# A change to a kernel

A Trainium2 kernel in Tile. Each change is traced through the code before it is run; then its result is given, and at the end why.

## The reference

~~~python
import jax, jax.numpy as jnp
from jax import lax
import numpy as np
D_MODEL = 1024
BATCH = 1
SEQ = 1024
DEPTH = 1
CHUNK = 64
N_META = 16
D_MIX = D_MODEL
D_ATTN = D_MIX // 2
HEAD_DIM = 64
N_HEADS = D_ATTN // HEAD_DIM
D_POOL = D_MIX - D_ATTN
POOL_WINDOWS = (2, 4, 8, 16)
N_POOL_GROUPS = len(POOL_WINDOWS)
POOL_GROUP_DIM = D_POOL // N_POOL_GROUPS
D_IN = 3 * D_ATTN + N_HEADS + D_POOL
D_FF = ((8 * D_MODEL + 3 * 256 - 1) // (3 * 256)) * 256
Q_BLOCK = 128
EPS = 1e-6
kernel_name = "hymba_fox_poolformer_block"
def _rmsnorm(x, w):
    x32 = x.astype(jnp.float32)
    y = x32 * lax.rsqrt(jnp.mean(x32 * x32, axis=-1, keepdims=True) + EPS)
    return (y * w.astype(jnp.float32)).astype(x.dtype)
def _forgetting_attention(q, k, v, cum_logf):
    L = q.shape[2]
    scale = HEAD_DIM ** -0.5
    outs = []
    for q0 in range(0, L, Q_BLOCK):
        q1 = min(q0 + Q_BLOCK, L)
        qb = q[:, :, q0:q1]
        kp = k[:, :, :q1]
        vp = v[:, :, :q1]
        s = jnp.einsum("bhqd,bhkd->bhqk", qb, kp).astype(jnp.float32) * scale
        s = s + (cum_logf[:, :, q0:q1, None] - cum_logf[:, :, None, :q1])
        t_idx = jnp.arange(q0, q1)[:, None]
        s_idx = jnp.arange(q1)[None, :]
        s = jnp.where(s_idx <= t_idx, s, -jnp.inf)
        p = jax.nn.softmax(s, axis=-1).astype(v.dtype)
        outs.append(jnp.einsum("bhqk,bhkd->bhqd", p, vp))
    return jnp.concatenate(outs, axis=2)
def _trailing_mean_minus_self(u, window):
    L = u.shape[1]
    cs = jnp.concatenate([jnp.zeros_like(u[:, :1]), jnp.cumsum(u, axis=1)], axis=1)
    t = jnp.arange(L)
    lo = jnp.maximum(t + 1 - window, 0)
    total = cs[:, 1:] - cs[:, lo]
    count = (t + 1 - lo).astype(jnp.float32)[None, :, None]
    return total / count - u
def _layer(h, norm1_w, w_in, b_fgate, q_norm_w, k_norm_w, w_pool, pool_scale,
           w_out, norm2_w, w_gate, w_up, w_down):
    B, L, _ = h.shape
    n1 = _rmsnorm(h, norm1_w)
    proj = n1 @ w_in.astype(h.dtype)
    q, k, v, fg, u = jnp.split(
        proj, [D_ATTN, 2 * D_ATTN, 3 * D_ATTN, 3 * D_ATTN + N_HEADS], axis=-1)
    q = _rmsnorm(q.reshape(B, L, N_HEADS, HEAD_DIM), q_norm_w).transpose(0, 2, 1, 3)
    k = _rmsnorm(k.reshape(B, L, N_HEADS, HEAD_DIM), k_norm_w).transpose(0, 2, 1, 3)
    v = v.reshape(B, L, N_HEADS, HEAD_DIM).transpose(0, 2, 1, 3)
    log_f = jax.nn.log_sigmoid((fg + b_fgate.astype(fg.dtype)).astype(jnp.float32))
    cum_logf = jnp.cumsum(log_f.transpose(0, 2, 1), axis=-1)
    a_out = _forgetting_attention(q, k, v, cum_logf)
    a_out = a_out.transpose(0, 2, 1, 3).reshape(B, L, D_ATTN)
    u32 = u.astype(jnp.float32)
    pooled = jnp.stack(
        [_trailing_mean_minus_self(u32[..., g * POOL_GROUP_DIM:(g + 1) * POOL_GROUP_DIM], w)
         for g, w in enumerate(POOL_WINDOWS)], axis=2).astype(h.dtype)
    p_out = jnp.einsum("blgc,gcd->blgd", pooled, w_pool.astype(h.dtype)).reshape(B, L, D_POOL)
    p_out = p_out * pool_scale.astype(h.dtype)
    mix = jnp.concatenate([a_out, p_out], axis=-1) @ w_out.astype(h.dtype)
    h = h + mix
    n2 = _rmsnorm(h, norm2_w)
    ffn = (jax.nn.silu(n2 @ w_gate.astype(h.dtype)) * (n2 @ w_up.astype(h.dtype))) @ w_down.astype(h.dtype)
    return h + ffn
def setup_inputs(seed: int = 0) -> dict:
    key = jax.random.key(seed)
    ks = jax.random.split(key, 16)
    x = jax.random.normal(ks[0], (BATCH, SEQ, D_MODEL), jnp.float32)
    meta_tokens = jax.random.normal(ks[1], (N_META, D_MODEL), jnp.float32)
    norm1_w = 1.0 + 0.05 * jax.random.normal(ks[2], (DEPTH, D_MODEL), jnp.float32)
    w_in = jax.random.normal(ks[3], (DEPTH, D_MODEL, D_IN), jnp.float32) * D_MODEL ** -0.5
    w_in = w_in.at[:, :, 3 * D_ATTN:3 * D_ATTN + N_HEADS].multiply(0.1)
    b_fgate = 2.0 + 2.0 * jax.random.uniform(ks[4], (DEPTH, N_HEADS), jnp.float32)
    q_norm_w = 1.0 + 0.05 * jax.random.normal(ks[5], (DEPTH, HEAD_DIM), jnp.float32)
    k_norm_w = 1.0 + 0.05 * jax.random.normal(ks[6], (DEPTH, HEAD_DIM), jnp.float32)
    w_pool = jax.random.normal(ks[7], (DEPTH, N_POOL_GROUPS, POOL_GROUP_DIM, POOL_GROUP_DIM),
                               jnp.float32) * POOL_GROUP_DIM ** -0.5
    pool_scale = 1.0 + 0.1 * jax.random.normal(ks[8], (DEPTH, D_POOL), jnp.float32)
    w_out = jax.random.normal(ks[9], (DEPTH, D_MIX, D_MODEL), jnp.float32) * D_MIX ** -0.5
    norm2_w = 1.0 + 0.05 * jax.random.normal(ks[10], (DEPTH, D_MODEL), jnp.float32)
    w_gate = jax.random.normal(ks[11], (DEPTH, D_MODEL, D_FF), jnp.float32) * D_MODEL ** -0.5
    w_up = jax.random.normal(ks[12], (DEPTH, D_MODEL, D_FF), jnp.float32) * D_MODEL ** -0.5
    w_down = jax.random.normal(ks[13], (DEPTH, D_FF, D_MODEL), jnp.float32) * D_FF ** -0.5
    return {"x": x, "meta_tokens": meta_tokens, "norm1_w": norm1_w, "w_in": w_in,
            "b_fgate": b_fgate, "q_norm_w": q_norm_w, "k_norm_w": k_norm_w,
            "w_pool": w_pool, "pool_scale": pool_scale, "w_out": w_out,
            "norm2_w": norm2_w, "w_gate": w_gate, "w_up": w_up, "w_down": w_down}
def reference(x, meta_tokens, norm1_w, w_in, b_fgate, q_norm_w, k_norm_w, w_pool,
              pool_scale, w_out, norm2_w, w_gate, w_up, w_down):
    B = x.shape[0]
    meta = jnp.broadcast_to(meta_tokens.astype(x.dtype)[None], (B, N_META, D_MODEL))
    h = jnp.concatenate([meta, x], axis=1)
    for layer in range(DEPTH):
        h = _layer(h, norm1_w[layer], w_in[layer], b_fgate[layer], q_norm_w[layer],
                   k_norm_w[layer], w_pool[layer], pool_scale[layer], w_out[layer],
                   norm2_w[layer], w_gate[layer], w_up[layer], w_down[layer])
    return h[:, N_META:]
_drawn_inputs = setup_inputs
def setup_inputs(seed=0):
    import zlib
    import numpy as np
    out = dict(_drawn_inputs(seed))
    spreads = {}
    factors = {'q_norm_w': 6.835, 'k_norm_w': 6.639}
    for name, (base, spread) in spreads.items():
        noise = np.random.default_rng([zlib.crc32(name.encode()), seed]).standard_normal(out[name].shape)
        drawn = base * np.exp(spread * noise) if base else spread * noise
        out[name] = __import__('jax').numpy.asarray(drawn.astype(out[name].dtype))
    for name, factor in factors.items():
        out[name] = (out[name] * factor).astype(out[name].dtype)
    return out
~~~

## The kernel

This version passes the check below. Parts that the changes do not touch are left out, as marked.

~~~python
from contextlib import ExitStack
import concourse.bass as bass
import concourse.tile as tile
from concourse import mybir
from concourse._compat import with_exitstack
FT = mybir.dt.float32
FR = mybir.dt.float32r
AF = mybir.ActivationFunctionType
OP = mybir.AluOpType
AX = mybir.AxisListType
D = 1024
KT = D // 128
META = 16
SEQ = 1024
L = META + SEQ
NH = 8
HD = 64
NP = NH // 2
FF = 2816
NF = FF // 128
ST = 9
EPS = 1e-6
BIG = 1e30
# ... lines 24 to 37 stand in the diff
        return f"{s}_{cnt[0]}"
    def ut(cols, dt=FT, s="u"):
        return U.tile([128, cols], dt, tag="u", bufs=NU, padded_shape=None, name=nm(s))
    def hs(cols, dt=FT, s="h"):
        return U.tile([128, cols], dt, tag="hs", bufs=NHS, name=nm(s))
    def ps(s="ps"):
        return PSP.tile([128, 512], FT, tag="ps", name=nm(s))
    def const(shape, dt, s):
        return U.tile(shape, dt, name=s, bufs=1)
    def f(ap):
        return ap.bitcast(FT)
    mm = nc.tensor.matmul
    V, A, G = nc.vector, nc.scalar, nc.gpsimd
    def table(i):
        A.add_instruction(mybir.InstLoadActFuncSet(name=nc.get_next_instruction_name(), engine=mybir.EngineType.Activation,
                                                   act_func_set_id=i, ins=[], outs=[]))
    onesf = const([128, 128], FT, "onesf")
    G.memset(onesf, 1.0)
    identf = hs(128, FT, "identf")
    G.affine_select(identf, onesf, pattern=[[1, 128]], compare_op=OP.is_equal, fill=0.0, base=0, channel_multiplier=-1)
    ident = const([128, 128], FR, "ident")
    V.tensor_copy(ident, identf)
    ones = const([128, 128], FR, "ones")
    V.tensor_copy(ones, onesf)
    tri = const([128, 128], FT, "tri")
    G.affine_select(tri, onesf, pattern=[[1, 128]], compare_op=OP.is_ge, fill=0.0, base=0, channel_multiplier=-1)
    bones = const([128, 128], FR, "bones")
# ... lines 65 to 73 stand in the diff
    sel = const([16, 8], FT, "sel")
    V.tensor_copy(sel, onesf[:16, :8])
    G.affine_select(sel, sel, pattern=[[1, 8]], compare_op=OP.is_equal, fill=0.0, base=0, channel_multiplier=-1)
    sel2 = hs(8, FT, "sel2")
    G.affine_select(sel2[:16], onesf[:16, :8], pattern=[[1, 8]], compare_op=OP.is_equal, fill=0.0, base=8, channel_multiplier=-1)
    V.tensor_add(sel, sel, sel2[:16])
    n1 = const([128, KT], FT, "n1")
    n2 = const([128, KT], FT, "n2")
    qw = const([128, 1], FT, "qw")
    kw = const([128, 1], FT, "kw")
# ... lines 84 to 86 left out
    def split_w(stage, cols, mk, he, le):
        h, l = mk(cols, FR, "wh"), mk(cols, FR, "wl")
        if he is A:
            A.activation(h, stage, AF.Copy)
        else:
            he.tensor_copy(h, stage)
        le.tensor_tensor(l, stage, f(h), op=OP.subtract)
        return h, l
    def load(src, cols, mk, eng=None):
        t = mk(cols, FT, "wst")
        (eng or nc.sync).dma_start(t, src)
        return t
    def aux(cols, dt=FT, s="ax"):
        return U.tile([128, cols], dt, tag="aux", bufs=NAUX, name=nm(s))
    def rsqrt_newton(g, t, tmp, e1=None):
        (e1 or V).tensor_tensor(tmp, t, g, op=OP.mult)
        V.scalar_tensor_tensor(tmp, tmp, -0.5, g, op0=OP.mult, op1=OP.mult)
        V.scalar_tensor_tensor(g, tmp, 1.5, g, op0=OP.add, op1=OP.mult)
    table(6)
    xh, xl = [], []
# ... lines 107 to 109 left out
    k0_ps = [ps("k0") for _ in CH3]
# ... lines 111 to 117 left out
    for k in range(KT):
        xs = ut(L, FT, "xs")
# ... lines 120 to 143 left out
        W = slice(128 * k, 128 * k + 128)
# ... lines 145 to 158 left out
    V.tensor_scalar(kw, kw, 8.0, None, op0=OP.mult)
# ... lines 160 to 162 left out
    v32 = [ut(1024, FT, "v32") for _ in range(5)]
    rcol = const([128, ST], FT, "rcol")
    def v_mm(j):
        sz = min(128, L - 128 * j)
        T = slice(128 * j, 128 * j + sz)
        p = ps("v")
        for k in range(KT):
            vh, vl = wv[k // 2]
            W = slice(512 * (k % 2), 512 * (k % 2) + 512)
            mm(p[:sz], xh[k][:, T], vh[:, W], start=k == 0, stop=False)
            mm(p[:sz], xh[k][:, T], vl[:, W], start=False, stop=False)
            mm(p[:sz], xl[k][:, T], vh[:, W], start=False, stop=k == KT - 1)
        return p
    def v_evac(j, p):
        sz = min(128, L - 128 * j)
        A.activation(v32[j // 2][:sz, 512 * (j % 2):512 * (j % 2) + 512], p[:sz], AF.Copy, scale=rcol[:sz, j:j + 1])
    vp = v_mm(0)
    acch, accl = split_w(sqacc, L, ut, A, V)
    rb = ut(L, FT, "rb")
    qrow = ut(L, FT, "qrow")
    pc = ps()
    for j in range(ST):
        sz = min(128, L - 128 * j)
# ... lines 186 to 190 left out
    pc2 = pc[:, :2 * ST].rearrange("p (j e) -> p j e", e=2)
    V.tensor_scalar(qcol[:, 0:8], pc2[:, 0:8, 0], 1.0 / D, EPS, op0=OP.mult, op1=OP.add)
    V.tensor_scalar(qcol[:16, 8:9], pc2[:16, 8:9, 0], 1.0 / D, EPS, op0=OP.mult, op1=OP.add)
    A.activation(rcol, qcol, AF.Ln)
    A.activation(rcol, rcol, AF.Exp, scale=-0.5)
    rsqrt_newton(rcol, qcol, rtmp)
    for c, (o, n) in enumerate(CH3):
        p = ps()
        mm(p[:, :n], ones, acch[:, o:o + n], start=True, stop=False)
        mm(p[:, :n], ones, accl[:, o:o + n], start=False, stop=True)
# ... lines 201 to 210 stand in the diff
        A.activation(s, p[:, :n], AF.Square)
        V.tensor_tensor(l, s, f(h), op=OP.subtract)
        def rest():
            p2 = ps("ss")
            mm(p2[:, :n], bones, h, start=True, stop=False)
            mm(p2[:, :n], bones, l, start=False, stop=True)
            t, g, s2 = hs(n, FT, "t"), hs(n, FT, "g"), hs(n, FT, "s2")
# ... lines 218 to 235 stand in the diff
        for j in range(ST):
            sz = min(128, L - 128 * j)
            mm(pz[:sz, 8 * j:8 * j + 8], fgT[:16, 128 * j:128 * j + sz], sel, start=True, stop=True)
        z = hs(72, FT, "z")
        z3 = z.rearrange("p (j h) -> p j h", h=8)
        V.memset(z, 0.0)
        pz3 = pz[:, :72].rearrange("p (j h) -> p j h", h=8)
        V.tensor_tensor(z3[:, 0:8], pz3[:, 0:8], rcol[:, 0:8, None].to_broadcast([128, 8, 8]), op=OP.mult)
        V.tensor_tensor(z3[:16, 8:9], pz3[:16, 8:9], rcol[:16, 8:9, None].to_broadcast([16, 1, 8]), op=OP.mult)
        V.tensor_tensor(z3, z3, bfg[:, None, :].to_broadcast([128, ST, 8]), op=OP.add)
        mn, d = hs(72, FT, "mn"), hs(72, FT, "d")
        V.tensor_scalar(mn, z, 0.0, None, op0=OP.min)
        V.scalar_tensor_tensor(d, mn, 2.0, z, op0=OP.mult, op1=OP.subtract)
        A.activation(d, d, AF.Exp)
        table(5)
        A.activation(d, d, AF.Ln, bias=1.0)
        table(6)
        lf = hs(72, FT, "lf")
        V.tensor_tensor(lf, mn, d, op=OP.subtract)
        yield
        pl, pt = ps("cl"), ps("ct")
# ... lines 257 to 271 left out
        V.scalar_tensor_tensor(ka4[:, :, :, 1:2], c3[:, :, :, None], -1.0, f(ka4)[:, :, :, 0:1], op0=OP.mult, op1=OP.subtract)
        yield
        pk = None
        for j in range(ST):
            sz = min(128, L - 128 * j)
            if j % 4 == 0:
                pk = ps("kt")
            o = 128 * (j % 4)
            nc.tensor.transpose(pk.bitcast(FR)[:32, o:o + sz], kaf[:sz, 32 * j:32 * j + 32], ident[:sz, :sz])
# ... lines 281 to 286 stand in the diff
        v_evac(j - 1, vp)
        vp = vn
        next(gt, None)
        if j == 2:
            A.activation(rb, qrow, AF.Ln)
            A.activation(rb, rb, AF.Exp, scale=-0.5)
# ... lines 293 to 300 stand in the diff
        for k in range(KT):
            W = slice(128 * k, 128 * k + 128)
            mm(p[:, :n], wh[:, W], xh[k][:, o:o + n], start=k == 0, stop=False)
# ... lines 304 to 310 stand in the diff
            w = 1 << i
            lo = 2 * w - 1
# ... lines 313 to 341 stand in the diff
    wps = aux(512, FT, "wps")
# ... lines 343 to 350 stand in the diff
            S = slice(512 * b, 512 * b + 512)
            p = ps("pm")
            mm(p, wph[:, W], ph[:, S], start=True, stop=False)
            mm(p, wpl[:, W], ph[:, S], start=False, stop=False)
            mm(p, wph[:, W], pl[:, S], start=False, stop=True)
            A.activation(h[:, S], p, AF.Copy, scale=psc[:, g:g + 1])
            V.scalar_tensor_tensor(l[:, S], p, psc[:, g:g + 1], f(h)[:, S], op0=OP.mult, op1=OP.subtract)
# ... lines 358 to 410 stand in the diff
        V.tensor_copy(t[:, :, 64:66], onesf[:, 0:8].rearrange("p (a e) -> p a e", e=2))
    heads = {}
    def stack(h):
        q, k = q32[h // 2], k32[h // 2]
# ... lines 415 to 442 stand in the diff
        mp = U.tile([128, 4, 3], FT, tag="mp", bufs=3, name=nm("mp"))
        mparts[h, b] = mp
        G.memset(mp, -3e38)
        steps = []
        for a in range(4):
            i = 4 * b + a
            T = slice(128 * i, 128 * i + 128)
            Ls = META + 128 * (i + 1)
            nch = -(-Ls // 512)
            sizes = {1: [Ls], 2: [Ls // 2] * 2, 3: [348, 346, 346]}[nch]
            o = 0
            for c, n in enumerate(sizes):
                def step(T=T, o=o, n=n, a=a, c=c, last=c == nch - 1):
                    p = ps("s")
                    mm(p[:, :n], Q1[:, T], K1[:, o:o + n], start=True, stop=False)
                    mm(p[:, :n], Q2[0:66, T], K2[0:66, o:o + n], start=False, stop=True)
                    if last:
                        V.tensor_tensor_reduce(p[:, :n], p[:, :n], maskB[:, 512 - n:], 1.0, -3e38, OP.add, OP.max,
                                               accum_out=mp[:, a, c:c + 1])
                    else:
                        V.tensor_reduce(mp[:, a, c:c + 1], p[:, :n], op=OP.max, axis=AX.X)
                steps.append(step)
                o += n
        return steps
    mcount = [0]
    def mt(h, b):
        Q2 = heads[h][1]
        mc = Mc[mcount[0] % 2]
        mcount[0] += 1
        mx = U.tile([128, 4], FT, tag="mx", bufs=3, name=nm("mx"))
        V.tensor_reduce(mx, mparts[h, b], op=OP.max, axis=AX.X)
        V.tensor_scalar(mc[:, :, 66:67], mx[:, :, None], -1.0, None, op0=OP.mult)
        V.scalar_tensor_tensor(mc[:, :, 67:68], mx[:, :, None], -1.0, f(mc)[:, :, 66:67], op0=OP.mult, op1=OP.subtract)
        def fin():
            p = ps("mt")
            for a in range(4):
                nc.tensor.transpose(p.bitcast(FR)[:68, 128 * a:128 * a + 128], mc[:, a, :], ident)
            A.activation(Q2[64:68, 512 * b:512 * b + 512], p[64:68], AF.Copy)
        return fin
    a32 = {}
# ... lines 483 to 580 stand in the diff
    def gu_prep(ft, up):
        s = load((w_up if up else w_g)[ft].rearrange("p k f -> p (k f)"), 1024, aux)
        return split_w(s, 1024, ut, A, G)
    def c_prep(m):
        s = hs(256, FT, "wos")
        nc.sync.dma_start(s, w_out[m, :, 2:4, :].rearrange("p k f -> p (k f)"))
        return split_w(s, 256, hs, A, V)
    wst[0, 0], wst[0, 1] = gu_prep(0, 0), gu_prep(0, 1)
    fill(99)
    g0 = [[ps("gu") for b in range(2)] for u in range(2)]
    def gu0_mm(k):
        W = slice(128 * k, 128 * k + 128)
        for u in range(2):
            wh, wl = wst[0, u]
            for b in range(2):
                S = slice(512 * b, 512 * b + 512)
                p = g0[u][b]
                mm(p, wh[:, W], hwh[k][:, S], start=k == 0, stop=False)
                mm(p, wl[:, W], hwh[k][:, S], start=False, stop=False)
                mm(p, wh[:, W], hwl[k][:, S], start=False, stop=k == KT - 1)
    wc = c_prep(0)
    for m in range(KT):
        wn = c_prep(m + 1) if m + 1 < KT else None
# ... lines 604 to 610 stand in the diff
            V.scalar_tensor_tensor(l[:, S], h2[m][:, S], n2[:, m:m + 1], f(h)[:, S], op0=OP.mult, op1=OP.subtract)
            A.activation(sq[:, S], h2[m][:, S], AF.Square)
        if m == 0:
            acc2 = sq
        else:
            G.tensor_tensor(acc2, acc2, sq, op=OP.add)
        hwh.append(h)
        hwl.append(l)
        if m >= 2:
            gu0_mm(m - 2)
        wc = wn
# ... lines 622 to 635 left out
        A.activation(g, g, AF.Exp, scale=-0.5)
        tmp = ut(SEQ, FT, "tm2")
        rsqrt_newton(g, t, tmp)
    def gu_mm(w, b):
        wh, wl = w
        S = slice(512 * b, 512 * b + 512)
        p = ps("gu")
        for k in range(KT):
            W = slice(128 * k, 128 * k + 128)
# ... lines 645 to 648 left out
    hid = {}
# ... lines 650 to 659 left out
    def up_evac(ft, pu, ts):
        h, l = ut(SEQ, FR, "hh"), ut(SEQ, FR, "hl")
        for b in range(2):
            S = slice(512 * b, 512 * b + 512)
            t = ts[b]
            V.tensor_tensor(t, pu[b], t, op=OP.mult)
            A.activation(h[:, S], t, AF.Copy)
            V.tensor_tensor(l[:, S], t, f(h)[:, S], op=OP.subtract)
        hid[ft] = (h, l)
    def prep_d(fs, m):
        n = 128 * len(fs)
        s = load(w_d[m, :, fs[0]:fs[-1] + 1, :].rearrange("p k f -> p (k f)"), n, hs)
# ... lines 672 to 696 stand in the diff
    up_evac(0, g0[1], gate_evac(0, g0[0]))
    ci = 0
    for ft in range(1, NF):
        pg = pg1 if ft == 1 else [gu_mm(wst[ft, 0], b) for b in range(2)]
        if ft + 1 < NF:
            wst[ft + 1, 0] = gu_prep(ft + 1, 0)
        ts = gate_evac(ft, pg)
        down_now = ci < len(chunks) and ft == chunks[ci][-1] + 1
# ... lines 705 to 711 stand in the diff
            down(chunks[ci], ci == len(chunks) - 1)
            ci += 1
    while ci < len(chunks):
        down(chunks[ci], ci == len(chunks) - 1)
        ci += 1
def kernel(**inputs):
    import numpy as np
    import concourse.bacc as _bacc
# ... lines 720 to 723 left out
    hT = np.concatenate([a["meta_tokens"], a["x"][0]], axis=0).T.reshape(KT, 128, L).transpose(1, 0, 2)
    w_in = a["w_in"][0]
    q, k = cols(w_in[:, 0:512], 4), cols(w_in[:, 512:1024], 4)
    w_qk = np.stack([q, k], axis=1).reshape(8, 128, KT, 128)
# ... lines 728 to 747 left out
    for name, x in arrays.items():
        x = np.ascontiguousarray(x)
        feed[f"in_{name}"] = x
        args.append(nc.dram_tensor(f"in_{name}", x.shape, mybir.dt.from_np(x.dtype), kind="ExternalInput").ap())
    args.append(nc.dram_tensor("outT", (KT, 128, SEQ), FT, kind="ExternalOutput").ap())
# ... lines 753 to 757 left out
~~~

## The check

Each version is built for the chip and then run in the instruction-level simulator with its race detector on. The run must end, and the outputs must be finite and agree with the reference within bounds. A version can fail by a data race, a semaphore race, a deadlock, NaN or inf, wrong values, a read of memory that it has not written, or a refusal by the build. The simulator fills memory that was never written with NaN and refuses most reads of bytes that still belong to an earlier tile. Tile gives a tile its slot at its first write; tiles of one tag take their slots in the order in which the code first writes them, while other ready work may be reordered; a deadlock over slots is found when the kernel is built.

## Change 1, to the kernel above

~~~diff
--- before.py
+++ after.py
@@ -24,14 +24,17 @@
 CH3 = ((0, 348), (348, 346), (694, 346))
 CHQ = ((16, 512), (528, 512))
 FCH = 3
-LA = 2
+LA = 3
+MAXN = {0: (2, 0, 0), 1: (2, 2, 2, 2, 2, 1, 1)}
+SUBV = 3
+FILL = [0] * 8 + [14 / 40] * 8
 @with_exitstack
 def block_kernel(ctx, tc, hT, n1w, w_f, w_v, w_u, w_qk, b_f, qnw, knw, w_pool, pscale, w_out, n2w, w_g, w_up, w_d, outT):
     nc = tc.nc
     U = ctx.enter_context(tc.tile_pool(name="U", bufs=1))
     PSP = ctx.enter_context(tc.tile_pool(name="PSP", bufs=8, space=bass.MemoryType.PSUM))
     ctx.enter_context(tc.manual_schedule())
-    NU, NHS, NAUX = 40, 9, 4
+    NU, NHS, NAUX = 40, 12, 3
     cnt = [0]
     def nm(s):
         cnt[0] += 1
@@ -65,9 +68,11 @@
     G.memset(f(bones), 0.0)
     for i in range(2):
         V.tensor_copy(bones[64 * i:64 * i + 64, 64 * i:64 * i + 64], onesf[64 * i:64 * i + 64, 0:64])
-    maskA = const([128, 128], FT, "maskA")
-    G.memset(maskA, 0.0)
-    G.affine_select(maskA, maskA, pattern=[[1, 128]], compare_op=OP.is_ge, fill=-BIG, base=0, channel_multiplier=-1)
+    maskA = const([128, 128], FR, "maskA")
+    maskf = hs(128, FT, "maskf")
+    G.memset(maskf, 0.0)
+    G.affine_select(maskf, maskf, pattern=[[1, 128]], compare_op=OP.is_ge, fill=-BIG, base=0, channel_multiplier=-1)
+    V.tensor_copy(maskA, maskf)
     maskB = const([128, 512], FT, "maskB")
     G.memset(maskB, 0.0)
     G.affine_select(maskB[:, 384:], maskB[:, 384:], pattern=[[-1, 128]], compare_op=OP.is_ge, fill=-BIG, base=0, channel_multiplier=1)
@@ -201,10 +206,6 @@
         V.tensor_scalar(qrow[:, o:o + n], p[:, :n], 1.0 / D, EPS, op0=OP.mult, op1=OP.add)
     q32, k32 = [None] * NP, [None] * NP
     later = []
-    def run_later():
-        for g in later:
-            g()
-        later.clear()
     def qk_evac(p, n, cols, w, out):
         h, l, s = hs(n, FR, "sqh"), hs(n, FR, "sql"), hs(n, FT, "sq")
         A.activation(h, p[:, :n], AF.Square)
@@ -218,18 +219,24 @@
             V.scalar_tensor_tensor(t, qrow[:, cols], 64.0 * EPS, p2[:, :n], op0=OP.mult, op1=OP.add)
             A.activation(g, t, AF.Ln)
             A.activation(g, g, AF.Exp, scale=-0.5)
-            rsqrt_newton(g, t, s2, G)
-            V.scalar_tensor_tensor(out, p[:, :n], w, g, op0=OP.mult, op1=OP.mult)
+            G.tensor_tensor(s2, t, g, op=OP.mult)
+            def last():
+                V.scalar_tensor_tensor(s2, s2, -0.5, g, op0=OP.mult, op1=OP.mult)
+                V.scalar_tensor_tensor(g, s2, 1.5, g, op0=OP.add, op1=OP.mult)
+                V.scalar_tensor_tensor(out, p[:, :n], w, g, op0=OP.mult, op1=OP.mult)
+            later.append(last)
         later.append(rest)
+    def run_later(now):
+        for g in now:
+            g()
     k32[0] = ut(L, FT, "k32")
     for (o, n), p in zip(CH3, k0_ps):
         qk_evac(p, n, slice(o, o + n), kw, k32[0][:, o:o + n])
-        g = later.pop()
-        vn = v_mm(1) if o == 0 else None
-        if vn is not None:
-            v_evac(0, vp)
-            vp = vn
-        g()
+    vn = v_mm(1)
+    v_evac(0, vp)
+    vp = vn
+    now, later[:] = later[:], []
+    run_later(now)
     KAT = []
     def gates():
         pz = ps("z")
@@ -281,6 +288,11 @@
             if j % 4 == 3 or j == ST - 1:
                 A.activation(KAT[0][:32, 512 * (j // 4):512 * (j // 4) + o + sz], pk[:32, :o + sz], AF.Copy)
         yield
+    order = [("q", 0)] + [(c, i) for i in range(1, NP) for c in "kq"] + [("u", g) for g in (3, 2, 1, 0)]
+    staged = []
+    def load_w(x):
+        c, i = order[x]
+        return load((w_u[i] if c == "u" else w_qk[2 * i + (c == "k")]).rearrange("p k f -> p (k f)"), 1024, aux)
     gt = gates()
     for j in range(2, ST):
         vn = v_mm(j)
@@ -293,8 +305,10 @@
             rtm = ut(L, FT, "rtm")
             rsqrt_newton(rb, qrow, rtm)
         if j == 6:
-            ws = load(w_qk[0].rearrange("p k f -> p (k f)"), 1024, aux)
-            wcur = split_w(ws, 1024, ut, A, V)
+            staged.append(load_w(0))
+        if j == 7:
+            staged.append(load_w(1))
+            wcur = split_w(staged.pop(0), 1024, ut, A, V)
     def proj_mm(w, o, n):
         wh, wl = w
         p = ps("pj")
@@ -304,7 +318,7 @@
             mm(p[:, :n], wl[:, W], xh[k][:, o:o + n], start=False, stop=False)
             mm(p[:, :n], wh[:, W], xl[k][:, o:o + n], start=False, stop=k == KT - 1)
         return p
-    pooled = [None] * 4
+    pooled, late_u, psplit = [None] * 4, [], {}
     def pool(g, u):
         src = u
         for i in range(g + 1):
@@ -313,29 +327,49 @@
             dst = ut(L, FT, "uw")
             G.tensor_tensor(dst[:, lo:], src[:, lo:], src[:, lo - w:L - w], op=OP.add)
             src = dst
-        V.scalar_tensor_tensor(u[:, META:], src[:, META:], 1.0 / (2 << g), u[:, META:], op0=OP.mult, op1=OP.subtract)
         pooled[g] = u[:, META:]
-    order = [("q", 0)] + [(c, i) for i in range(1, NP) for c in "kq"] + [("u", g) for g in (3, 2, 1, 0)]
-    def src_of(c, i):
-        return w_u[i] if c == "u" else w_qk[2 * i + (c == "k")]
+        def last():
+            V.scalar_tensor_tensor(pooled[g], src[:, META:], 1.0 / (2 << g), pooled[g], op0=OP.mult, op1=OP.subtract)
+        late_u.append(last)
     v_evac(ST - 1, vp)
     for x, (c, i) in enumerate(order):
-        if x + 1 < len(order):
-            ws = load(src_of(*order[x + 1]).rearrange("p k f -> p (k f)"), 1024, aux)
-            wnext = split_w(ws, 1024, ut, A, V)
+        if x + 2 < len(order):
+            staged.append(load_w(x + 2))
         if c == "u":
             t = ut(L, FT, "u")
         else:
             t = ut(L if c == "k" else SEQ, FT, c + "32")
             (k32 if c == "k" else q32)[i] = t
+        if x + 1 == len(order):
+            pb = [ps("pj") for _ in CH3]
+            for k in range(KT):
+                W = slice(128 * k, 128 * k + 128)
+                for p, (o, n) in zip(pb, CH3):
+                    mm(p[:, :n], wcur[0][:, W], xh[k][:, o:o + n], start=k == 0, stop=False)
+                    mm(p[:, :n], wcur[1][:, W], xh[k][:, o:o + n], start=False, stop=False)
+                    mm(p[:, :n], wcur[0][:, W], xl[k][:, o:o + n], start=False, stop=k == KT - 1)
+                if k in (1, 3, 5):
+                    g = 3 - k // 2
+                    if late_u:
+                        late_u.pop(0)()
+                    psplit[g] = split_w(pooled[g], SEQ, ut, A, V)
+            for p, (o, n) in zip(pb, CH3):
+                V.tensor_tensor(t[:, o:o + n], p[:, :n], rb[:, o:o + n], op=OP.mult)
+            pool(i, t)
+            break
         for o, n in CHQ if c == "q" else CH3:
             p = proj_mm(wcur, o, n)
-            run_later()
+            if o < 512 and n + o < 600 and x + 1 < len(order):
+                wnext = split_w(staged.pop(0), 1024, ut, A, V)
+            now, later[:] = later[:], []
+            if c == "u" and o > 512 and late_u:
+                late_u.pop(0)()
             if c == "u":
                 V.tensor_tensor(t[:, o:o + n], p[:, :n], rb[:, o:o + n], op=OP.mult)
             else:
                 a = o - META if c == "q" else o
                 qk_evac(p, n, slice(o, o + n), kw if c == "k" else qw, t[:, a:a + n])
+            run_later(now)
         if c == "u":
             pool(i, t)
         wcur = wnext
@@ -343,8 +377,8 @@
     nc.sync.dma_start(wps, w_pool.rearrange("p g f -> p (g f)"))
     wph, wpl = split_w(wps, 512, aux, A, V)
     mixp = [None] * 4
-    for g in (3, 2, 1, 0):
-        ph, pl = split_w(pooled[g], SEQ, ut, A, V)
+    def pool_map(g):
+        ph, pl = psplit[g]
         h, l = ut(SEQ, FR, "mph"), ut(SEQ, FR, "mpl")
         W = slice(128 * g, 128 * g + 128)
         for b in range(2):
@@ -358,53 +392,67 @@
         mixp[g] = (h, l)
     h2 = [None] * KT
     mixa = []
-    def out_mm(mix, wh, wl, half, off):
+    def out_mm(mix, w, half):
         p = ps("o")
         S = slice(512 * half, 512 * half + 512)
         n = len(mix)
         for k, (h, l) in enumerate(mix):
-            W = slice(off + 128 * k, off + 128 * k + 128)
-            mm(p, wh[:, W], h[:, S], start=k == 0, stop=False)
-            mm(p, wl[:, W], h[:, S], start=False, stop=False)
-            mm(p, wh[:, W], l[:, S], start=False, stop=k == n - 1)
+            W = slice(128 * k, 128 * k + 128)
+            mm(p, w[0][:, W], h[:, S], start=k == 0, stop=False)
+            mm(p, w[1][:, W], h[:, S], start=False, stop=False)
+            mm(p, w[0][:, W], l[:, S], start=False, stop=k == n - 1)
         return p
-    def out_prep(k0, k1, m, nm_):
-        n = 128 * (k1 - k0)
-        s = aux(nm_ * n, FT, "wos")
-        for x in range(nm_):
-            nc.sync.dma_start(s[:, n * x:n * x + n], w_out[m + x, :, k0:k1, :].rearrange("p k f -> p (k f)"))
-        return split_w(s, nm_ * n, aux, A, G)
     fill_q = []
+    jobs = []
+    def out_load(x):
+        mix_of, ks, m, first = jobs[x]
+        n = 128 * sum(k1 - k0 for k0, k1 in ks)
+        s, o = (hs if n <= 512 else aux)(n, FT, "wos"), 0
+        for k0, k1 in ks:
+            nc.sync.dma_start(s[:, o:o + 128 * (k1 - k0)], w_out[m, :, k0:k1, :].rearrange("p k f -> p (k f)"))
+            o += 128 * (k1 - k0)
+        if first:
+            h2[m] = ut(SEQ, FT, "h2")
+            nc.sync.dma_start(h2[m], hT[:, m, META:])
+        return s
+    def out_split(s):
+        n = s.shape[1]
+        if n > 512:
+            return split_w(s, n, aux, A, G)
+        t = aux(2 * n, FR, "wo")
+        h, l = t[:, :n], t[:, n:]
+        A.activation(h, s, AF.Copy)
+        G.tensor_tensor(l, s, f(h), op=OP.subtract)
+        return h, l
+    wo = {}
     def fill(n):
         while n and fill_q:
             fill_q.pop(0)()
             n -= 1
-    def out_fill(mix_of, k0, k1, first):
-        n = 128 * (k1 - k0)
-        nm_ = 1024 // n
-        st = {}
-        for m in range(KT):
-            for b in range(2):
-                def job(m=m, b=b):
-                    if m % nm_ == 0 and b == 0:
-                        st["w"] = st.pop("next", None) or out_prep(k0, k1, m, nm_)
-                    if first and b == 0:
-                        h2[m] = ut(SEQ, FT, "h2")
-                        nc.sync.dma_start(h2[m], hT[:, m, META:])
-                    p = out_mm(mix_of(), *st["w"], b, n * (m % nm_))
-                    S = slice(512 * b, 512 * b + 512)
-                    V.tensor_tensor(h2[m][:, S], p, h2[m][:, S], op=OP.add)
-                fill_q.append(job)
+    def out_job(x, b, p=None):
+        mix_of, ks, m, first = jobs[x]
+        if b == 0:
+            if x not in wo:
+                wo[x] = out_split(out_load(x))
+            if x + 1 < len(jobs):
+                wo[x + 1] = out_load(x + 1)
+        p = out_mm(mix_of(), wo[x], b) if p is None else p
+        S = slice(512 * b, 512 * b + 512)
+        V.tensor_tensor(h2[m][:, S], p, h2[m][:, S], op=OP.add)
+        if b == 1:
+            wo.pop(x)
+            if x + 1 < len(jobs):
+                wo[x + 1] = out_split(wo[x + 1])
+    def out_fill(mix_of, ks, ms, first):
+        for m in ms:
+            x = len(jobs)
+            jobs.append((mix_of, ks, m, first))
+            fill_q.extend([lambda x=x: out_job(x, 0), lambda x=x: out_job(x, 1)])
     vhb = []
     for i in range(2):
-        o = 64 * (1 - i)
-        parts = []
-        for t, nj in ((ut(1024, FR, "vh"), 4), (ut(1024, FR, "vh"), 4), (const([16, 256], FR, f"vhx{i}"), 1)):
-            t = t.rearrange("p (j c) -> p j c", c=256)
-            G.memset(f(t), 0.0)
-            V.tensor_copy(t[:, :, o:o + 64], onesf[:t.shape[0], None, 0:64].to_broadcast([t.shape[0], nj, 64]))
-            parts.append(t)
-        vhb.append(parts)
+        vhb.append([ut(192 * nj, FR, "vh").rearrange("p (j c) -> p j c", c=192) for nj in (5, 4)])
+        for t, nj in zip(vhb[i], (5, 4)):
+            V.tensor_copy(t[:, :, 64:128], onesf[:, None, 0:64].to_broadcast([128, nj, 64]))
     Mc = [const([128, 4, 68], FR, f"Mc{i}") for i in range(2)]
     for t in Mc:
         G.memset(f(t), 0.0)
@@ -415,28 +463,45 @@
         dma = nc.sync.dma_start
         T, B = slice(0, 64), slice(64, 128)
         R, O = (T, B) if h % 2 == 0 else (B, T)
-        Q1, Q2 = ut(SEQ, FR, "Q1"), ut(SEQ, FR, "Q2")
-        K1, K2 = ut(L, FR, "K1"), ut(L, FR, "K2")
-        G.memset(f(Q2)[64:68], 1.0)
-        dma(f(K2)[64:68], f(KAT[0])[4 * h:4 * h + 4])
-        A.activation(K1[R], k[R], AF.Copy)
-        A.activation(Q1[R], q[R], AF.Copy)
-        dma(f(K2)[T], f(K1)[R])
-        if h % 2:
-            dma(f(K1)[T], f(K1)[B])
-        dma(f(Q1)[O], f(Q1)[R])
-        V.tensor_tensor(Q2[T], q[R], f(Q1)[R], op=OP.subtract)
-        V.tensor_tensor(K1[B], k[R], f(K1)[R], op=OP.subtract)
-        heads[h] = (Q1, Q2, K1, K2)
+        t = []
+        def start():
+            t.extend([ut(SEQ, FR, "Q1"), ut(SEQ, FR, "Q2"), ut(L, FR, "K1"), ut(L, FR, "K2")])
+            dma(f(t[1])[64:66], f(KAT[0])[4 * h + 2:4 * h + 4, :SEQ])
+            dma(f(t[3])[64:68], f(KAT[0])[4 * h:4 * h + 4])
+        def kc(o, n):
+            C = slice(o, o + n)
+            A.activation(t[2][R, C], k[R, C], AF.Copy)
+            dma(f(t[3])[T, C], f(t[2])[R, C])
+            if h % 2:
+                dma(f(t[2])[T, C], f(t[2])[B, C])
+        def qc(o, n):
+            C = slice(o, o + n)
+            A.activation(t[0][R, C], q[R, C], AF.Copy)
+            dma(f(t[0])[O, C], f(t[0])[R, C])
+        def ql(o, n):
+            C = slice(o, o + n)
+            V.tensor_tensor(t[1][T, C], q[R, C], f(t[0])[R, C], op=OP.subtract)
+        def kl(o, n):
+            C = slice(o, o + n)
+            V.tensor_tensor(t[2][B, C], k[R, C], f(t[2])[R, C], op=OP.subtract)
+            if o:
+                heads[h] = tuple(t)
+        bg.extend([start, lambda: kc(0, 520), lambda: kc(520, 520), lambda: qc(0, 512), lambda: qc(512, 512),
+                   lambda: ql(0, 512), lambda: kl(0, 520), lambda: ql(512, 512), lambda: kl(520, 520)])
     def vsplit(h):
-        o, vb = 64 * (h % 2), vhb[h % 2]
-        for j in range(0, ST, 2):
-            sz = min(128, L - 128 * j)
-            nj = 2 if j + 1 < ST else 1
-            src = v32[j // 2].rearrange("p (a c) -> p a c", c=512)[:sz, 0:nj, 64 * h:64 * h + 64]
-            t, J = vb[j // 4], slice(j % 4, j % 4 + nj)
-            A.activation(t[:sz, J, o:o + 64], src, AF.Copy)
-            G.tensor_tensor(t[:sz, J, 128 + o:128 + o + 64], src, f(t)[:sz, J, o:o + 64], op=OP.subtract)
+        for j, a, e in ((0, 0, 2), (2, 0, 2), (4, 0, 1), (5, 1, 2), (6, 0, 2), (8, 0, 1)):
+            def piece(j=j, a=a, e=e):
+                sz = min(128, L - 128 * j)
+                src = v32[j // 2].rearrange("p (a c) -> p a c", c=512)[:sz, a:e, 64 * h:64 * h + 64]
+                t, J = vhb[h % 2][j // 5], slice(j % 5, j % 5 + e - a)
+                A.activation(t[:sz, J, 0:64], src, AF.Copy)
+                G.tensor_tensor(t[:sz, J, 128:192], src, f(t)[:sz, J, 0:64], op=OP.subtract)
+            bg.append(piece)
+    bg = []
+    def background(n):
+        while n and bg:
+            bg.pop(0)()
+            n -= 1
     mparts = {}
     def mx_steps(h, b):
         Q1, Q2, K1, K2 = heads[h]
@@ -483,98 +548,194 @@
     def sp_steps(h, b):
         Q1, Q2, K1, K2 = heads[h]
         vb = vhb[h % 2]
-        js = [j for j in range(ST) if 128 * j - META < 512 * (b + 1)]
+        last_j = 4 if b == 0 else ST - 1
         state = {}
-        P = {}
-        def front(j):
-            sz = min(128, L - 128 * j)
+        def cols_of(j):
             lo = 128 * j - META - 512 * b
-            c0 = max(lo, 0)
-            n = 512 - c0
-            T = slice(128 * j, 128 * j + sz)
-            F = slice(512 * b + c0, 512 * b + 512)
+            return lo, max(lo, 0)
+        def front(js, g):
             p = ps("st")
-            mm(p[:sz, :n], K1[:, T], Q1[:, F], start=True, stop=False)
-            mm(p[:sz, :n], K2[:68, T], Q2[:68, F], start=False, stop=True)
-            x0 = c0 - lo
-            nx = min(n, 128 - x0)
-            if nx > 0:
-                V.tensor_tensor(p[:sz, :nx], p[:sz, :nx], maskA[:sz, x0:x0 + nx], op=OP.add)
-            ph, p32, pl = hs(512, FR, "ph"), hs(512, FT, "p32"), hs(512, FR, "pl")
-            A.activation(p32[:sz, :n], p[:sz, :n], AF.Exp)
-            V.tensor_copy(ph[:sz, :n], p32[:sz, :n])
-            V.tensor_tensor(pl[:sz, :n], p32[:sz, :n], f(ph)[:sz, :n], op=OP.subtract)
-            P[j] = (ph, pl, sz, c0, n)
-        def back(j):
-            if j == 0:
+            p32 = ut(512, FT, "p32")
+            g["p32"], g["parts"] = p32, []
+            o = 0
+            for j in js:
+                sz = min(128, L - 128 * j)
+                lo, c0 = cols_of(j)
+                n = 512 - c0
+                T, F = slice(128 * j, 128 * j + sz), slice(512 * b + c0, 512 * b + 512)
+                x0 = c0 - lo
+                nx = min(n, 128 - x0)
+                mm(p[:sz, o:o + n], K1[:, T], Q1[:, F], start=True, stop=False)
+                if nx > 0:
+                    mm(p[:sz, o:o + nx], ident[:sz, :sz], maskA[:sz, x0:x0 + nx], start=False, stop=False)
+                mm(p[:sz, o:o + n], K2[:68, T], Q2[:68, F], start=False, stop=True)
+                if g["parts"] and g["parts"][-1][0] == sz:
+                    g["parts"][-1][2] = o + n
+                else:
+                    g["parts"].append([sz, o, o + n])
+                o += n
+            for sz, o0, o1 in g["parts"]:
+                A.activation(p32[:sz, o0:o1], p[:sz, o0:o1], AF.Exp)
+        def mid(g, sub):
+            ph, pl, p32 = hs(512, FR, "ph"), hs(512, FR, "pl"), g["p32"]
+            g["P"] = ph, pl
+            for sz, o0, o1 in g["parts"]:
+                V.tensor_copy(ph[:sz, o0:o1], p32[:sz, o0:o1])
+                sub.tensor_tensor(pl[:sz, o0:o1], p32[:sz, o0:o1], f(ph)[:sz, o0:o1], op=OP.subtract)
+        def back(js, g):
+            if js[0] == 0:
                 state["pv"] = ps("pv")
             pv = state["pv"]
-            ph, pl, sz, c0, n = P.pop(j)
-            last = j == js[-1]
-            mm(pv[:, c0:], vb[j // 4][:sz, j % 4, 0:128], ph[:sz, :n], start=j == 0, stop=False)
-            mm(pv[:, c0:], vb[j // 4][:sz, j % 4, 128:256], ph[:sz, :n], start=False, stop=False)
-            mm(pv[:, c0:], vb[j // 4][:sz, j % 4, 0:128], pl[:sz, :n], start=False, stop=last)
-        def end():
+            ph, pl = g["P"]
+            o = 0
+            for j in js:
+                sz = min(128, L - 128 * j)
+                lo, c0 = cols_of(j)
+                n = 512 - c0
+                v = vb[j // 5][:sz, j % 5]
+                mm(pv[:, c0:], v[:, 0:128], ph[:sz, o:o + n], start=j == 0, stop=False)
+                mm(pv[:64, c0:], v[:, 128:192], ph[:sz, o:o + n], start=False, stop=False)
+                mm(pv[:, c0:], v[:, 0:128], pl[:sz, o:o + n], start=False, stop=j == last_j)
+                o += n
+        N, Dn = slice(0, 64), slice(64, 128)
+        def end_a():
             pv = state["pv"]
-            e = h % 2
-            N, Dn = slice(64 * e, 64 * e + 64), slice(64 * (1 - e), 64 * (1 - e) + 64)
+            r = state["r"] = ut(512, FT, "r")
+            A.activation(r[Dn], pv[Dn], AF.Ln)
+            A.activation(r[Dn], r[Dn], AF.Exp, scale=-1.0)
+        def end_b():
+            pv, r = state["pv"], state["r"]
             if h % 2 == 0 and b == 0:
                 a32[h // 2] = ut(SEQ, FT, "a32")
-            r, t = hs(512, FT, "r"), hs(512, FT, "rt")
-            A.activation(r[Dn], pv[Dn], AF.Ln)
-            A.activation(r[Dn], r[Dn], AF.Exp, scale=-1.0)
-            V.tensor_tensor(t[Dn], pv[Dn], r[Dn], op=OP.mult)
-            V.scalar_tensor_tensor(t[N], t[Dn], 2.0, r[Dn], op0=OP.subtract, op1=OP.mult)
-            V.scalar_tensor_tensor(a32[h // 2][N, 512 * b:512 * b + 512], pv[N], -1.0, t[N], op0=OP.mult, op1=OP.mult)
+            V.tensor_tensor(pv[Dn], pv[Dn], r[Dn], op=OP.mult)
+            V.scalar_tensor_tensor(r[N], pv[Dn], 2.0, r[Dn], op0=OP.subtract, op1=OP.mult)
+            E = slice(64 * (h % 2), 64 * (h % 2) + 64)
+            V.scalar_tensor_tensor(a32[h // 2][E, 512 * b:512 * b + 512], pv[N], -1.0, r[N], op0=OP.mult, op1=OP.mult)
             if h % 2 and b:
-                mixa.append(split_w(a32[h // 2], SEQ, ut, A, G))
-        return [lambda j=j: front(j) for j in js], [lambda j=j: back(j) for j in js], end
+                mh, ml = ut(SEQ, FR, "mh"), ut(SEQ, FR, "ml")
+                mixa.append((mh, ml))
+                for S in (slice(0, 512), slice(512, 1024)):
+                    def piece(S=S):
+                        A.activation(mh[:, S], a32[h // 2][:, S], AF.Copy)
+                        G.tensor_tensor(ml[:, S], a32[h // 2][:, S], f(mh)[:, S], op=OP.subtract)
+                    bg.append(piece)
+        groups = ((0,), (1,), (2, 3, 4)) if b == 0 else ((0,), (1,), (2,), (3,), (4,), (5,), (6, 7, 8))
+        out = []
+        for x, js in enumerate(groups):
+            g = {}
+            out.append((lambda js=js, g=g: front(js, g), lambda sub, g=g: mid(g, sub), lambda js=js, g=g: back(js, g),
+                        (end_a, end_b) if x == len(groups) - 1 else None))
+        return out
     units = [(h, b) for h in range(NH) for b in range(2)]
-    out_fill(lambda: mixp, 4, 8, True)
-    out_fill(lambda: mixa[0:2], 0, 2, False)
+    out_fill(lambda: mixp, ((4, 8),), range(0, 8), True)
+    out_fill(lambda: mixa[0:2], ((0, 2),), range(0, 8), False)
+    wo[0] = out_split(out_load(0))
+    for g in (3, 2, 1):
+        pool_map(g)
+    late_u.pop(0)()
+    psplit[0] = split_w(pooled[0], SEQ, ut, A, V)
+    held = []
+    def out_part(p, w, b, ks, last):
+        S = slice(512 * b, 512 * b + 512)
+        for k in ks:
+            W = slice(128 * k, 128 * k + 128)
+            h, l = mixp[k]
+            mm(p, w[0][:, W], h[:, S], start=k == 3, stop=False)
+            mm(p, w[1][:, W], h[:, S], start=False, stop=False)
+            mm(p, w[0][:, W], l[:, S], start=False, stop=last)
+    for b in range(2):
+        held.append(ps("o"))
+        out_part(held[b], wo[0], b, (3, 2, 1), False)
     stack(0)
+    pool_map(0)
+    background(4)
+    for b in range(2):
+        out_part(held[b], wo[0], b, (0,), True)
+        fill_q.pop(0)
+        out_job(0, b, held[b])
+        background(3)
     vsplit(0)
-    fill(3)
+    for _ in range(7):
+        fill(1)
+        background(2)
+    stack(1)
     for s in mx_steps(*units[0]):
         s()
+        background(2)
     fin = mt(*units[0])
-    fill(1)
+    fill(7)
     fin()
-    quota = [0.0]
+    ahead = units[1:]
+    mq, fins, ready = [], [], {units[0]}
+    step, share = 0, 0.0
+    def max_next(k):
+        while k:
+            if not mq:
+                if not ahead or ahead[0][0] not in heads:
+                    return
+                u = ahead.pop(0)
+                mq.extend((u, x) for x in mx_steps(*u))
+            u, x = mq.pop(0)
+            x()
+            if not mq:
+                fins.append((u, mt(*u), step))
+            k -= 1
+    def finish(age):
+        while fins and fins[0][2] <= step - age:
+            u, g, _ = fins.pop(0)
+            g()
+            ready.add(u)
+    behind, mids, ends = [], [], []
+    def drain(to):
+        while len(behind) > to:
+            g, e = behind.pop(0)
+            for m in mids:
+                m(V)
+            mids.clear()
+            g()
+            if e:
+                e[0]()
+                ends.append(e[1])
     for n, (h, b) in enumerate(units):
-        if b == 0 and h + 1 < NH:
+        while (h, b) not in ready:
+            if any(u == (h, b) for u, _, _ in fins):
+                finish(0)
+            else:
+                max_next(1)
+        if b == 0 and 0 < h < NH - 1:
             stack(h + 1)
         if b == 1 and h + 1 < NH:
+            background(99)
             vsplit(h + 1)
-        mxs = mx_steps(*units[n + 1]) if n + 1 < len(units) else []
-        fronts, backs, end = sp_steps(h, b)
-        nf, done, fin, fin_at = len(fronts), 0, None, 0
-        span = max(1, nf - 1)
-        total_fill = (12 if n < 8 else 13) / 8
-        share = total_fill / 2
-        for x in range(nf):
-            fronts[x]()
-            if x >= LA:
-                backs[x - LA]()
-            want = min(len(mxs), -(-len(mxs) * (x + 1) // span))
-            while done < want:
-                mxs[done]()
-                done += 1
-            if done == len(mxs) and fin is None and mxs:
-                fin, fin_at = mt(*units[n + 1]), x
-            quota[0] += share / nf
-            if quota[0] >= 1:
+        for x, (front, mid, back, end) in enumerate(sp_steps(h, b)):
+            step += 1
+            front()
+            now, ends[:] = ends[:], []
+            for m in mids:
+                m(V if step % SUBV == 0 else G)
+            mids[:] = [mid]
+            finish(2)
+            max_next(MAXN[b][x])
+            for e in now:
+                e()
+            behind.append((back, end))
+            if len(behind) > LA:
+                g, e = behind.pop(0)
+                g()
+                if e:
+                    e[0]()
+                    ends.append(e[1])
+            background(3)
+            share += FILL[n]
+            while share >= 1:
                 fill(1)
-                quota[0] -= 1
-        quota[0] += total_fill - share
-        for x in range(nf - LA, nf):
-            if x == nf - 1 and fin:
-                fin()
-            backs[x]()
-            if quota[0] >= 1:
-                fill(1)
-                quota[0] -= 1
-        end()
+                share -= 1
+    while behind:
+        drain(len(behind) - 1)
+        fill(1)
+    for e in ends:
+        e()
+    background(99)
     hwh, hwl = [], []
     acc2 = None
     wst = {}
@@ -604,7 +765,7 @@
         h, l = ut(SEQ, FR, "hwh"), ut(SEQ, FR, "hwl")
         sq = ut(SEQ, FT, "sq2")
         for b in range(2):
-            p = out_mm(mixa[2:4], *wc, b, 0)
+            p = out_mm(mixa[2:4], wc, b)
             S = slice(512 * b, 512 * b + 512)
             V.tensor_tensor(h2[m][:, S], p, h2[m][:, S], op=OP.add)
             A.activation(h[:, S], h2[m][:, S], AF.Copy, scale=n2[:, m:m + 1])
@@ -672,25 +833,44 @@
         return split_w(s, n, hs, A, G)
     wd = {}
     def down(fs, last):
+        def part(m, b, p, xs):
+            S = slice(512 * b, 512 * b + 512)
+            w = wd[fs[0], m]
+            for x in xs:
+                W = slice(128 * x, 128 * x + 128)
+                h, l = hid[fs[x]]
+                mm(p, w[0][:, W], h[:, S], start=x == 0, stop=False)
+                mm(p, w[1][:, W], h[:, S], start=False, stop=False)
+                mm(p, w[0][:, W], l[:, S], start=False, stop=x == len(fs) - 1)
+        n = len(fs)
+        held = {}
         for m in range(KT):
-            w = wd.pop((fs[0], m), None) or prep_d(fs, m)
-            if m + 1 < KT:
-                wd[fs[0], m + 1] = prep_d(fs, m + 1)
+            for d in range(0, 2):
+                if m + d < KT and (fs[0], m + d) not in wd:
+                    wd[fs[0], m + d] = prep_d(fs, m + d)
+            if last and m == 0:
+                for b in range(2):
+                    held[0, b] = ps("d")
+                    part(0, b, held[0, b], range(n - 1))
+                for b in range(2):
+                    held[1, b] = ps("d")
+                    part(1, b, held[1, b], range(n - 1))
             for b in range(2):
                 S = slice(512 * b, 512 * b + 512)
-                p = ps("d")
-                for x, ft in enumerate(fs):
-                    W = slice(128 * x, 128 * x + 128)
-                    h, l = hid[ft]
-                    mm(p, w[0][:, W], h[:, S], start=x == 0, stop=False)
-                    mm(p, w[1][:, W], h[:, S], start=False, stop=False)
-                    mm(p, w[0][:, W], l[:, S], start=False, stop=x == len(fs) - 1)
+                p = held.pop((m, b), None)
+                if p is None:
+                    p = ps("d")
+                    part(m, b, p, range(n))
+                else:
+                    part(m, b, p, range(n - 1, n))
                 V.tensor_tensor(h2[m][:, S], p, h2[m][:, S], op=OP.add)
                 if last:
                     nc.sync.dma_start(outT[m][:, S], h2[m][:, S])
+            wd.pop((fs[0], m))
         for ft in fs:
             hid.pop(ft)
-    chunks = [list(range(i, min(i + FCH, NF))) for i in range(0, NF, FCH)]
+    chunks = [list(range(i, i + FCH)) for i in range(0, NF - FCH - 1, FCH)]
+    chunks.append(list(range(chunks[-1][-1] + 1, NF)))
     wst[1, 1] = gu_prep(1, 1)
     pg1 = [gu_mm(wst[1, 0], b) for b in range(2)]
     norm2()
@@ -705,7 +885,7 @@
         pu = [gu_mm(wst[ft, 1], b) for b in range(2)]
         if ft + 1 < NF:
             wst[ft + 1, 1] = gu_prep(ft + 1, 1)
-        if down_now:
+        if down_now or ft == NF - 1:
             wd[chunks[ci][0], 0] = prep_d(chunks[ci], 0)
         up_evac(ft, pu, ts)
         if down_now:
~~~

### Trace

1. Hunks in order.
- Constants: `LA = 3`, `MAXN`, `SUBV`, `FILL`; tag `hs` 12 slots, tag `aux` 3.
- `maskA` becomes FR, built through an `hs` tile.
- `qk_evac` splits into `rest` and `last`; `run_later(now)` takes a list; the k0 tiles wait longer.
- Projection weights are staged two ahead through `aux`.
- `pool` defers its last op to `late_u`; the final u projection runs k-outer over 3 banks, with `psplit` inside.
- `out_fill` becomes a `jobs` table with `out_load`/`out_split`/`out_job`.
- `vhb` is 4 `u` tiles, 192 columns per j; `stack` and `vsplit` go into `bg`.
- `sp_steps` returns groups of (front, mid, back, ends); a new main loop follows.
- `down` holds 4 banks in the last chunk; the last chunk has 4 ff tiles.

2. Space. `hs` gains 3 x 2048 = 6144 B; `aux` loses 4096 B; the two `vhx` constants of 256 floats lose 2048 B. The sum is 0, `hs` tiles stay at most 512 columns (prep_d with 4 ff gives 512), and the 128-column `maskA` keeps its size.

3. Does the deferred `last` exhaust `hs` or PSUM? Each chunk takes h, l, s (3), then t, g, s2 (3). k0: 9 + 3 = 12 at the first `rest`, after which its h, l, s are free. Through the v loop g and s2 of three chunks (6 slots) and 3 banks stay live, with v tiles 2 and gate tiles `cl`, `ct`: 7 banks. The remaining gate lines are left out. In steady state `now` is [rest n-1, last n-2]: 2 + 3 + 3 + 3 = 11 `hs`, and 4 banks. The printed counts fit.

4. Staging. Loads 0 and 1 come at j = 6, 7, with split 0 at j = 7; x = 0 loads 2 and splits 1. `order` has 11 entries; x = 9 splits entry 10. `o < 512 and n + o < 600` holds only for the first chunk of either list (528 or 348 against 694). `aux` holds at most 3.

5. `late_u`: u3's last op runs at x = 8, u2's at x = 9, u1's at x = 10, k = 1; psplit 3, 2, 1 follow at k = 1, 3, 5; u0's runs before `psplit[0]`. Every split comes after its own last op. `u` slots at k = 5: xh, xl 16, v32 5, q and k 8, rb 1, KAT 1 if it has this tag, weights 2, u1 1, psplits 4, new 2: 40 of 40. `t` is first written after the loop, when xh and xl are free.

6. `u` slots before attention. q, k 8, v32 5, KAT 1, vhb 4, mixp 8, stack 0 4, h2[0..5] 6 = 36; stack 1 makes 40. Five mx steps with `background(2)` cover its 9 pieces, freeing q32[0] and k32[0] (38). The next 7 fills add h2[6] and h2[7] (40), then free mixp. It fits. `aux` there: wph, wpl, wo[0] = 3.

7. Stack writers: K2[64:68] and Q2[64:66] come by DMA from KAT. Q2[64:66] takes rows 4h+2, 4h+3. Those same rows are K2's 66:68, which multiply the -max rows and so must be ones; the lines that fill them are left out. Q2[66:68] is written by `fin` before any front reads `Q2[:68]`, as `ready` gates the unit. K1's two halves are both written before `heads[h]` is set.

8. Groups. b = 0, js (2,3,4): n = 272 + 144 + 16 = 432 columns, in one bank. b = 1, (6,7,8): the same widths, parts [128, 0:416] and [16, 416:432]. A later `start=True` in that bank clears bits, not data, by the Trainium skill's page "PSUM — Partial Sum Buffer"; the earlier j's group is already complete, so nothing is lost. pv begins with a full 512-column write at j = 0 and `pv[:64]` accumulates after it. `end_b` gives each VectorE op only one PSUM input.

9. Are the two members of `mixa[0:2]` both there when the first mixa fill is traced? `mixa.append((mh, ml))` stands in `end_b`, under `if h % 2 and b`. Units (1,1) and (3,1) therefore supply members 0 and 1.

10. Fill queue. `out_fill` queues 16 jobs on mixp, then 16 on `lambda: mixa[0:2]`. Popped before the main loop: 2 (job 0), 7 and 7 = 16. The next `fill(1)` is job 8, b = 0: m = 0, columns 0:512, ks (0,2).

11. When does that fill come? `FILL = [0] * 8 + [14 / 40] * 8`. Unit n = 8 is (4,0), with 3 groups. `share += FILL[n]`: 0.35, 0.70, 1.05. So it runs in step x = 2 of unit 8.

12. When does `end_b` of (3,1) run? Let s be that unit's last step. Each step appends one entry and pops one if `len(behind) > LA`, with LA = 3. After s, `behind` holds s-2, s-1, s. Step s+1 pops s-2, s+2 pops s-1, s+3 pops s. At s+3 the pop runs back and `e[0]()`, which is `end_a`, then `ends.append(e[1])`. `end_b` waits for `now, ends[:] = ends[:], []` of step s+4, that is (4,1), x = 0. Unit 8, x = 2 is exactly s+3.

13. Within s+3 the order is: `for e in now` (empty), append, pop, `end_a`, `background(3)`, share, `fill(1)`. The while loop on `ready` adds no step and touches no ends. So at job 8, b = 0 `mixa` has length 1.

14. Does anything fail loudly? The slice `mixa[0:2]` gives one pair. In `out_mm`, `n = len(mix)` = 1, so k = 0 has start and, with `k == n - 1`, stop. The group closes properly and the second 128 weight rows are never used. `V.tensor_tensor(h2[m][:, S], p, h2[m][:, S], op=OP.add)` adds the half sum. mixa[0] was written long before, so every value is finite. Dependency tracking cannot help, because the missing matmul is never traced.

15. Is it made good later? Job 8, b = 1 comes at share 1.05 - 1 + 3 x 0.35, in step s+6, with both members. `c_prep` covers only `mixa[2:4]`. No line redoes heads 2 and 3 for h2[0][:, 0:512]. The loss is a 128-row share of w_out over 128 features and 512 tokens, a sizeable part of the mix; it also enters norm2 and the FFN.

16. Remaining: `down` for the last chunk (18..21) holds 4 banks, finishes them at m = 0 and 1, and reads hid only after the loop. `wd` of m and m+1 is prepared in time. This holds.

17. Weighing. The counts fit, tightly, on the printed lines. The fault of steps 9 to 15 is fixed at trace time and occurs on every schedule: heads 2 and 3 drop out of one output block. A finite but wrong result is forecast.

Verdict before the run: it gives wrong values (chance of passing: 4 in 100).

### Result

The version gave wrong values.

~~~text
output 0 (1, 1024, 1024): relative error 6.831e-02 (under 2e-2 is asked for); farthest at (0, 61, 107): 0.6270853877067566 for -1.1640124320983887
~~~

## Trying a fix

Steps 9 to 15 found it: the farthest point (0, 61, 107), token 61 and feature 107, lies in h2[0][:, 0:512], and 6.831e-02 fits the missing member. `FILL` must start after `mixa[1]` is appended and both its deferred pieces are traced.

~~~diff
--- before.py
+++ after.py
@@ -28,5 +28,5 @@
 MAXN = {0: (2, 0, 0), 1: (2, 2, 2, 2, 2, 1, 1)}
 SUBV = 3
-FILL = [0] * 8 + [14 / 40] * 8
+FILL = [0] * 10 + [14 / 30] * 6
 @with_exitstack
 def block_kernel(ctx, tc, hT, n1w, w_f, w_v, w_u, w_qk, b_f, qnw, knw, w_pool, pscale, w_out, n2w, w_g, w_up, w_d, outT):
~~~

Units 10 to 15 have 30 steps, so about 14 fills remain in the loop and the drain takes the rest. The first fill comes seven steps after unit 9's third step, by which `background(3)` has traced both pieces of `mixa[1]`. Each fill still needs one bank and one staged `hs` tile, and the u tiles live as long as before. The main risk is a second numerical fault hidden by the first. Chance of passing: 87 in 100.

The patched version passed the check.

The run confirms that the later `FILL` start gives right values in the check; the patched version was not run on a chip. The patch cures the fault: each `mixa[0:2]` job now traces both members. It gives up the planned fills in units 8 and 9. The order still rests on step counts, since no line tests the length of `mixa`. The forecast's 30 steps and seven steps recount.

## Why change 1 failed

The deciding rule comes from the code: a slice of a short Python list is silently shorter, and `out_mm` takes its length from what it is given. Before the change, `end()` ran at the close of each unit and split the pair at once, so both members were traced before unit 8 began. The missing matmuls are absent from the program itself, so a chip would compute the same wrong sum; not run there.

The trace in hindsight. The forecast of wrong values was right. Steps 9 to 13 decided it, and their numbers recount. Step 15's s+6 also holds: 0.05 + 1.05 = 1.10. By then the six `vsplit` pieces and both split pieces of `mixa[1]` have been traced.

Step 3 is false in two counts, "2 + 3 + 3 + 3 = 11 `hs`" and "9 + 3 = 12" for k0; both are too high, so its conclusion stands. Each s is last read in its own `qk_evac`, h and l by the two matmuls in `rest` before t is first written, and t by the `G.tensor_tensor` in `rest`. When `rest` n-1 has written its t, g, s2 (3), the steady state also holds h, l of chunk n (2) and g, s2 of chunk n-2 (2): 7. The first `rest` of k0 holds t, g, s2 (3) and h, l of the two other chunks (4): also 7.

Steps 3, 5, 6 and 7 leaned on left-out lines (gate tiles, KAT's tag, the ones rows). The patched version keeps those parts and passed, which settles these doubts for the check.

To carry over. When deferred closures slice a list that other deferred code fills, and a change alters when either of them runs, count the step at which each element is appended and its writes traced against the step of the first use.
